# A change to a kernel

A Trainium2 kernel in raw Bass. Each change is traced through the code before it is run; then its result is given, and at the end why.

## The inputs

From the reference program:

~~~python
D_MODEL = 1024
BATCH = 1
SEQ = 512
DEPTH = 1
CHUNK = 64
EPS = 1e-6
GMLP_BLOCK = 128
GMLP_GROUPS = 4
GMLP_GROUP_DIM = 128
GMLP_WIDTH = GMLP_GROUPS * GMLP_GROUP_DIM
HG_HEADS = 8
HG_DK = 128
HG_DV = D_MODEL // HG_HEADS
HG_WIDTH = HG_HEADS * HG_DK
HG_VWIDTH = HG_HEADS * HG_DV
N_BRANCH = 2
D_FF = 4 * D_MODEL
IN_SPLITS = (GMLP_WIDTH, GMLP_WIDTH, HG_WIDTH, HG_WIDTH, HG_VWIDTH, HG_VWIDTH, D_MODEL, D_MODEL)
IN_COLS = sum(IN_SPLITS)
DEPTH_2 = 2
N_EVEN = (DEPTH_2 + 1) // 2
N_ODD = DEPTH_2 // 2
D_FF_2 = 2816
N_MOD = 9
ATT_HEADS = 4
ATT_QK_DIM = 64
ATT_V_DIM = 2 * ATT_QK_DIM
QK_COLS = ATT_HEADS * 2 * ATT_QK_DIM
ATT_WIDTH = ATT_HEADS * ATT_V_DIM
Q_BLOCK = 128
POOL_WINDOWS = (2, 4, 8, 16)
POOL_GROUPS = len(POOL_WINDOWS)
POOL_WIDTH = D_MODEL // 2
POOL_GROUP_DIM = POOL_WIDTH // POOL_GROUPS
AB_IN_WIDTH = 2 * QK_COLS + ATT_WIDTH + POOL_WIDTH
MIX_WIDTH = ATT_WIDTH + POOL_WIDTH
CONV_WIDTH = D_MODEL
CONV_K = 3
_drawn_inputs = setup_inputs
def setup_inputs(seed=0):
    out = dict(first_inputs(seed))
    for name, value in second_inputs(seed + 1).items():
        if name != "x":
            out[name + "_2"] = value
    return out
def setup_inputs(seed=0):
    import zlib
    import numpy as np
    out = dict(_drawn_inputs(seed))
    spreads = {}
    factors = {'gmlp_ln_g': 2.988,
     'gmlp_ln_b': 7.623,
     'hg_norm_g': 2.676,
     'qk_norm_g_2': 8.0,
     'lambda_q1_2': 64.0,
     'lambda_k1_2': 200.0,
     'lambda_q2_2': 4.299,
     'lambda_k2_2': 2.82,
     'subln_g_2': 2.913}
    for name, (base, spread) in spreads.items():
        noise = np.random.default_rng([zlib.crc32(name.encode()), seed]).standard_normal(out[name].shape)
        drawn = base * np.exp(spread * noise) if base else spread * noise
        out[name] = __import__('jax').numpy.asarray(drawn.astype(out[name].dtype))
    for name, factor in factors.items():
        out[name] = (out[name] * factor).astype(out[name].dtype)
    return out
~~~

## The kernel

This version passes the check below. Parts that the changes do not touch are left out, as marked.

~~~python
from contextlib import ExitStack
import concourse.bass as bass
from concourse import mybir
F32 = mybir.dt.float32
F32R = mybir.dt.float32r
I32 = mybir.dt.int32
U8 = mybir.dt.uint8
ALU = mybir.AluOpType
ACT = mybir.ActivationFunctionType
AX = mybir.AxisListType
ds = bass.ds
P = 128
EPS = 1e-6
class Steps:
    def __init__(self, sem, names, reps=1, base=0):
        self.sem, self.names, self.base, self.per = sem, list(names), base, len(names)
        assert len(set(self.names)) == self.per
        self.end = base + reps * self.per
        self.place = {n: k for k, n in enumerate(self.names)}
        self.cursor = 0
    def one(self, name):
        assert self.names[self.cursor % self.per] == name, (name, self.names[self.cursor % self.per])
        self.cursor += 1
        return 1
    def after(self, name, i=0):
        k = self.base + self.place[name] + 1
        return k + i * self.per if isinstance(i, int) else i * self.per + k
    def before(self, i=0):
        return self.base + i * self.per if isinstance(i, int) else i * self.per + self.base
def at(reg, stride, const):
    return reg * stride + const
def hybrid_two_block_kernel(
# ... lines 33 to 37 left out
):
    _, S, D = x.shape
    DK = D // P
    NT = S // P
    PAN = 2 * P
    UNIT = DK * PAN
    GW = gmlp_ln_g.shape[1]
    FF = w_ff1.shape[2]
    FFG = FF // D
    FF2 = ffn_wg_2.shape[3]
    PAIRS = D // PAN
    HALVES = [64, 32, 16, 8, 4, 2, 1]
    LV = len(HALVES)
    MODS = w_ada_2.shape[2] // P
    AQ = w_ada_2.shape[2] // FFG
    AC = AQ // P
    LAM_INIT = 0.8 - 0.6 * 1.0
    WIN = (2, 4, 8, 16)
    ZU, ZV = 0, GW
    ZQ, ZF, ZI, ZO, GA, GB = (2 * GW + k * D for k in range(6))
    U_HG = 0
    U_GM = U_HG + 4 * PAIRS
    U_MIX = U_GM + 4
    U_OUT = U_MIX + 4 * PAIRS
    U_FF = U_OUT + 4
    u = U_FF + 8 * FFG
    GROUPS = []
# ... lines 65 to 68 left out
    U_FFN = {}
    U_AB = U_ABO = U_C = U_CO = 0
# ... lines 71 to 80 left out
    U_END = u
    assert U_END % 2 == 0
    ctx = ExitStack()
    with ctx:
        cursor = [(nc.sbuf_usable_end - nc.sbuf_bytes_remaining + 31) // 32 * 32]
        def sb(name, shape, dt, offset=None):
            size = {F32: 4, F32R: 4, I32: 4, U8: 1}[dt]
            for n in shape[1:]:
                size *= n
            if offset is None:
                offset = cursor[0]
                cursor[0] = (offset + size + 31) // 32 * 32
            return nc.alloc_sbuf_tensor_at(name, shape, dt, offset=offset)
        def sem(name):
            return ctx.enter_context(nc.semaphore(name))
# ... lines 96 to 99 left out
        a_hi = sb("a_hi", [P, DK, S], F32R)
        a_lo = sb("a_lo", [P, DK, S], F32R)
# ... lines 102 to 112 left out
        mod = sb("mod", [P, 2, MODS], F32)
        b_cols = sb("b_cols", [P, 2, MODS], F32)
# ... lines 115 to 117 left out
        c_act = sb("c_act", [P, DK], F32)
# ... lines 119 to 123 left out
        KB = 1024
        def ar(name, shape, dt, kb):
            return sb(name, shape, dt, arena + kb * KB)
# ... lines 127 to 130 left out
        b_hi = ar("b_hi", [P, DK, S], F32R, 48)
        b_lo = ar("b_lo", [P, DK, S], F32R, 64)
# ... lines 133 to 148 left out
        def level_scores(v):
            if v == LV:
                return pm[:, 0:2, :].rearrange("p b (t n) -> p (b t) n", n=P)
            return pm[:, (v + 2) % 4, :].rearrange("p (t n) -> p t n", n=P // 2)
        def per_head(buf):
            return buf[:, :, :].rearrange("p a n -> p (a n)")[:, 0:2 * 768].rearrange("p (h n) -> p h n", h=2)
# ... lines 155 to 164 left out
        ada_in = ar("ada_in", [P, 2, AQ], F32, 0)
        ada_acc = ar("ada_acc", [P, 2, AQ], F32, 18)
        ada_tr = ar("ada_tr", [P, AQ], F32, 37)
        ada_red = ar("ada_red", [P, 2, AQ // 32], F32, 47)
# ... lines 169 to 179 left out
        po = ctx.enter_context(nc.psum_tensor("po", [P, 2, 2, S], F32))
        pm = ctx.enter_context(nc.psum_tensor("pm", [P, 4, S], F32))
# ... lines 182 to 189 left out
        ada_landed = [sem("ada_landed0"), sem("ada_landed1")]
        gm_landed = sem("gm_landed")
        at_landed = sem("at_landed")
        stored = [sem("stored0"), sem("stored1")]
        s_pre_pe, s_pre_dve, s_pre_act = sem("pre_pe"), sem("pre_dve"), sem("pre_act")
        s_n_act, s_n_dve, s_n_pe = sem("norm_act"), sem("norm_dve"), sem("norm_pe")
        s_r_act, s_r_dve = sem("gates_act"), sem("gates_dve")
        s_h_act, s_h_dve, s_h_pe = sem("hg_act"), sem("hg_dve"), sem("hg_pe")
        s_g_act, s_g_dve, s_g_pe = sem("gm_act"), sem("gm_dve"), sem("gm_pe")
        s_m_act, s_m_dve = sem("mix_act"), sem("mix_dve")
        s_f_act, s_f_dve, s_f_pe, s_ada = sem("ff_act"), sem("ff_dve"), sem("ff_pe"), sem("ada_dve")
        s_mods = sem("mods")
        s_w_act, s_w_dve = sem("ffn_act"), sem("ffn_dve")
        s_a_act, s_a_dve, s_a_pe = sem("at_act"), sem("at_dve"), sem("at_pe")
        s_c_act, s_c_dve = sem("cv_act"), sem("cv_dve")
        s_o_pe, s_o_dve = sem("out_pe"), sem("out_dve")
        pre_pe = Steps(s_pre_pe, ["vec", "b0", "b1"] + [f"x{k}" for k in range(DK)])
        pre_dve = Steps(s_pre_dve, ["zero", "vec", "b0", "b1", "c1", "c2", "c3"] + [f"x{k}" for k in range(DK)])
        pre_act = Steps(s_pre_act, ["ec"])
        NORMS = ["mix", "ffn", "final", "00", "01", "02", "10", "11", "12"]
        norm_act, norm_dve, norm_pe = {}, {}, {}
# ... lines 211 to 243 left out
        gm_dve = Steps(s_g_dve, ["wz"] + [f"bn{t}" for t in range(NT)] + [f"ag{t}" for t in range(NT)]
                       + [f"n{t}" for t in range(NT)] + [f"g{t}" for t in range(NT)] + [f"b{t}" for t in range(NT)]
                       + [f"{n}{g}" for g in range(4) for n in ("mb", "mu", "dl")])
        gm_pe = Steps(s_g_pe, ["ws", "mix"])
        mix_act = Steps(s_m_act, ["mh"], reps=PAIRS)
        mix_dve = Steps(s_m_dve, ["m", "ml"], reps=PAIRS, base=1)
        ff_act = Steps(s_f_act, [f"hi{v}" for v in range(4)], reps=FFG)
        ff_dve = Steps(s_f_dve, [f"{n}{v}" for v in range(4) for n in ("hid", "lo")], reps=FFG, base=1)
        ff_pe = Steps(s_f_pe, ["mod"], reps=FFG, base=1)
        names = [f"a{k}{l}" for k in range(DK) for l in range(2)]
        names += ["tr0", "rd0", "tr1", "rd1", "mod"]
        ada = Steps(s_ada, names, reps=FFG, base=len(names))
        mods = Steps(s_mods, [f"{n}{l}{j}" for l in range(2) for j in range(3) for n in ("gain", "gate")] + ["sub8"])
        ffn_act, ffn_dve = {}, {}
        ba, bd = 0, 1
        for l in range(2):
            for j in range(2):
                for g, n in enumerate(GROUPS):
                    ffn_act[l, j, g] = Steps(s_w_act, ["hi"], reps=n // 2, base=ba)
                    ffn_dve[l, j, g] = Steps(s_w_dve, ["lo"], reps=n // 2, base=bd)
                    ba, bd = ffn_act[l, j, g].end, ffn_dve[l, j, g].end
        TILES = [(h, i) for h in range(4) for i in range(NT)]
# ... lines 266 to 300 left out
        C_MIX, C_FFN, C_FINAL, C_NG, C_CONV, C_PS, C_C, C_SUB, C_HG, C_QG = 0, 8, 16, 24, 72, 96, 100, 108, 109, 110
        def norm_cols(name):
            plain = {"mix": C_MIX, "ffn": C_FFN, "final": C_FINAL}
            if name in plain:
                return cols[:, plain[name]:plain[name] + DK], zero8[:, :]
            l, j = int(name[0]), int(name[1])
            return mgain[:, 3 * l + j, :], mod[:, l, 3 * j * DK:(3 * j + 1) * DK]
        AHEAD = [8, 12, 17, 22, 27, 32, 37, 42, 51, 55, 59]
# ... lines 309 to 312 left out
        def taken(eng, un, banks=2):
            s = un % 2
            eng.wait_ge(out_taken[s], un - s + 2 + banks)
        def wait_x(eng, name, k):
            if name == "mix":
                eng.wait_ge(s_pre_dve, pre_dve.after(f"x{k}"))
            elif name == "00":
                eng.wait_ge(s_n_dve, norm_dve["final"].after(f"x{k}"))
            else:
                taken(eng, x_unit[name] + k // 2, k % 2 + 1)
        block = ctx.enter_context(nc.Block())
        @block.sync
        def _(sp):
# ... lines 326 to 342 left out
            def load(slot, free, src):
                if free is not None:
                    sp.wait_ge(split_done, free)
                kc = src.shape[1]
                dst = w_raw[:, slot, 0:kc * PAN].rearrange("p (k n) -> p k n", k=kc)
                sp.dma_start(dst, src).then_inc(raw_landed[slot], 16)
            def view(w):
                return w.rearrange("(k p) n -> p k n", p=P)
# ... lines 351 to 362 left out
            def square(w, u0, n=4):
                v = view(w)
                with sp.Fori(0, n // 2) as i:
                    for k in range(2):
                        load(k, at(i, 4, 2 * (u0 + k) - 2), v[:, :, ds(i * 2 * PAN + k * PAN, PAN)])
# ... lines 368 to 370 left out
            with sp.Fori(0, FFG) as g:
                for k in range(4):
                    load(k % 2, at(g, 16, 2 * (U_FF + k) - 2), wf1[:, :, ds(g * D + k * PAN, PAN)])
                for k in range(4):
                    load(k % 2, at(g, 16, 2 * (U_FF + 4 + k) - 2),
                         wf2[ds(g, 1), :, :, k * PAN:(k + 1) * PAN].rearrange("g p k n -> p (g k) n"))
            def ffn(l, j):
                vg, vu = view(ffn_wg_2[l, j]), view(ffn_wu_2[l, j])
                r0 = 0
                for g, n in enumerate(GROUPS):
                    u0 = U_FFN[l, j, g]
                    with sp.Fori(0, n // 2) as i:
                        load(0, at(i, 4, 2 * u0 - 2), vg[:, :, ds(i * PAN + r0, PAN)])
                        load(1, at(i, 4, 2 * u0), vu[:, :, ds(i * PAN + r0, PAN)])
                    square(ffn_wd_2[l, j, r0:r0 + n * P, :], u0 + n)
                    r0 += n * P
# ... lines 387 to 404 left out
        def _(pool):
# ... lines 406 to 417 left out
            pool.wait_ge(consts_ready, 8)
            pool.iota(xor_i[:, :], pattern=[[0, P]], base=0, channel_multiplier=1).then_inc(consts_ready, 1)
            pool.iota(col_i[:, :], pattern=[[1, P]], base=0, channel_multiplier=0).then_inc(consts_ready, 1)
            pool.iota(dif_i[:, :], pattern=[[1, P]], base=0, channel_multiplier=-1).then_inc(consts_ready, 1)
            pool.memset(zero8[:, :], 0.0).then_inc(consts_ready, 1)
            pool.memset(eps_col[:, :], EPS).then_inc(consts_ready, 1)
            pool.memset(one_col[:, :], 1.0).then_inc(consts_ready, 1)
            def split(s, landed, free, first):
                pool.wait_ge(raw_landed[s], landed)
                if free is not None:
                    pool.wait_ge(chunk_done, free)
                pool.wait_ge(consts_ready, 14)
                pool.tensor_tensor(w_hi[:, s, :], w_raw[:, s, :], zero8[:, 0:1].to_broadcast([P, UNIT]), ALU.add)\
                    .then_inc(split_done, 1)
                pool.wait_ge(split_done, first)
                pool.tensor_tensor(w_lo[:, s, :], w_raw[:, s, :], w_hi[:, s, :].bitcast(F32),
                                   ALU.subtract).then_inc(split_done, 1)
# ... lines 435 to 440 left out
        def _(pe):
            def product(slot, un, kc, hi, lo, wait_k=None):
                pe.wait_ge(split_done, at(un, 2, 2))
                pe.wait_ge(out_taken[slot], at(un, 1, 2 - slot))
                order = [(k, b) for k in range(kc) for b in range(2)]
                if wait_k is None:
                    order = [(k, b) for b in range(2) for k in range(kc)]
                for k, b in order:
                    if wait_k is not None and b == 0:
                        wait_k(k)
                    wh = w_hi[:, slot, k * PAN + b * P:k * PAN + (b + 1) * P]
                    wl = w_lo[:, slot, k * PAN + b * P:k * PAN + (b + 1) * P]
                    o = po[:, slot, b, :]
                    pe.matmul(o, wh, hi[:, k, :], start=(k == 0), stop=False)
                    pe.matmul(o, wh, lo[:, k, :], start=False, stop=False)
                    mm = pe.matmul(o, wl, hi[:, k, :], start=False, stop=(k == kc - 1))
                    if k == kc - 1:
                        mm.then_inc(chunk_done, 1)
            def product_tokens(slot, un, wait_k=None):
                pe.wait_ge(split_done, at(un, 2, 2))
                pe.wait_ge(out_taken[slot], at(un, 1, 2 - slot))
                o = po[:, slot, :, :].rearrange("p b (t n) -> p (b t) n", n=PAN)
                for t in range(NT):
                    for k in range(DK):
                        if wait_k is not None and t == 0:
                            wait_k(k)
                        ah, al = a_hi[:, k, t * P:(t + 1) * P], a_lo[:, k, t * P:(t + 1) * P]
# ... lines 468 to 473 left out
            def norm_sum(name):
                pe.wait_ge(s_n_dve, norm_dve[name].after(f"add{DK - 3}"))
                pe.matmul(pm[:, 0, :], ones[:, :], ssq[:, :], start=True, stop=False)
                for k in (DK - 2, DK - 1):
                    pe.wait_ge(s_n_act, norm_act[name].after(f"sq{k}"))
                    mm = pe.matmul(pm[:, 0, :], ones[:, :], sq[:, k % 2, :], start=False, stop=(k == DK - 1))
                mm.then_inc(s_n_pe, norm_pe[name].one("sum"))
            def normed(name):
                return lambda k: pe.wait_ge(s_n_dve, norm_dve[name].after(f"lo{k}"))
            pe.wait_ge(consts_ready, 14)
            pe.wait_ge(s_pre_dve, pre_dve.after("zero"))
# ... lines 485 to 500 left out
            def sixteenth(slot, un, tokens, j):
                if j == 0:
                    pe.wait_ge(split_done, at(un, 2, 2))
                    pe.wait_ge(out_taken[slot], at(un, 1, 2 - slot))
                if tokens:
                    o = po[:, slot, :, :].rearrange("p b (t n) -> p (b t) n", n=PAN)
# ... lines 507 to 527 left out
            def pair(p, tokens):
                u0 = p * 4 + (U_HG + 4)
                def ahead(j0, j1):
                    for j in range(j0, j1):
                        m = j // 16
                        sixteenth(m % 2, u0 + m, m in tokens, j % 16)
                ahead(0, AHEAD[0])
                for n, v in enumerate([LV] + list(range(LV))):
                    if v == LV:
                        pe.wait_ge(s_h_dve, hg_dve.before(p))
                        pe.wait_ge(s_r_act, fr_act.after("qc", p))
                    else:
# ... lines 540 to 581 left out
            pe.wait_ge(gm_landed, 4 * 16)
            pe.wait_ge(s_h_dve, hg_dve.end)
            for g in range(4):
                mm = pe.transpose(pm[:, 0, g * P:(g + 1) * P], gm_in[:, 0, g * P:(g + 1) * P], ident[:, :])
# ... lines 586 to 592 left out
            with pe.Fori(0, PAIRS) as i:
                u0 = i * 4 + U_MIX
                product(0, u0, DK, a_hi, a_lo)
                product(1, u0 + 1, GW // P, d_hi, d_lo,
                        lambda k: pe.wait_ge(s_g_dve, gm_dve.after(f"dl{k}")))
                product(0, u0 + 2, DK, a_hi, a_lo)
                product(1, u0 + 3, DK, c_hi, c_lo)
            def down(u0, kc, wait_k):
                with pe.Fori(0, 2) as i:
                    for v in range(2):
                        product(v, i * 2 + u0 + v, kc, b_hi, b_lo, wait_k if v == 0 else None)
            down(U_OUT, DK, lambda k: pe.wait_ge(s_m_dve, mix_dve.after("ml", k // 2)))
            norm_sum("ffn")
            with pe.Fori(0, FFG) as g:
                u0 = g * 8 + U_FF
                for v in range(4):
                    product(v % 2, u0 + v, DK, a_hi, a_lo, normed("ffn") if v == 0 else None)
                for v in range(4):
                    product(v % 2, u0 + 4 + v, DK, b_hi, b_lo,
                            (lambda k: pe.wait_ge(s_f_dve, ff_dve.after(f"lo{k // 2}", g))) if v == 0 else None)
                pe.wait_ge(s_ada, ada.after("rd1", g))
                pe.wait_ge(masks_ready, LV + 4 + 17)
                for r in range(4):
                    mm = pe.matmul(pm[:, 3, 0:2 * AC].rearrange("p (l j) -> p l j", l=2), quarter_cols[:, r, :],
                                   ada_red[:, :, :].rearrange("p l (j r) -> p l j r", r=4)[:, :, :, r],
                                   start=(r == 0), stop=(r == 3))
                mm.then_inc(s_f_pe, ff_pe.one("mod"))
            norm_sum("final")
            def ffn(l, j):
                name = f"{l}{2 * j}"
                norm_sum(name)
                for g, n in enumerate(GROUPS):
                    u0 = U_FFN[l, j, g]
                    with pe.Fori(0, n // 2) as i:
                        product(0, i * 2 + u0, DK, a_hi, a_lo, normed(name) if g == 0 else None)
                        product(1, i * 2 + u0 + 1, DK, a_hi, a_lo)
                    down(u0 + n, n, lambda k: pe.wait_ge(s_w_dve, ffn_dve[l, j, g].after("lo", k // 2)))
            ffn(0, 0)
            norm_sum("01")
            def head_sum(v):
                pe.wait_ge(s_a_act, at_act.after(f"sq{v}"))
                for b in range(2):
                    mm = pe.matmul(pm[:, 2 * (v % 2) + b, :], half_ones[:, :], ev[:, v % 2, b * S:(b + 1) * S],
                                   start=True, stop=True)
                mm.then_inc(s_a_pe, at_pe.one(f"n{v}"))
# ... lines 638 to 656 left out
            def scores(n):
                h, i = TILES[n]
                if n >= 2:
                    ph, pi = TILES[n - 2]
                    pe.wait_ge(s_a_act, at_act.after(f"rso{ph}" if pi == NT - 1 else f"e1{ph}{pi}"))
                for r in range(2):
                    mm = pe.matmul(pm[:, 2 * (n % 2) + r, 0:(i + 1) * P],
                                   qk[64 * r:64 * r + 64, h, i * P:(i + 1) * P],
                                   qk[64 * r:64 * r + 64, 4 + h, 0:(i + 1) * P], start=True, stop=True)
                mm.then_inc(s_a_pe, at_pe.one(f"s{h}{i}"))
# ... lines 667 to 691 left out
            with pe.Fori(0, PAIRS // 2) as i:
                for m in range(6):
                    product(m % 2, i * 6 + U_C + m, DK, a_hi, a_lo, normed("11") if m == 0 else None)
            down(U_CO, DK, lambda k: pe.wait_ge(s_c_dve, cv_dve.after(f"lo{k // 2}0")))
            ffn(1, 1)
            for t in range(NT):
# ... lines 698 to 706 left out
        def _(act):
            def done(un):
                act.wait_ge(chunk_done, at(un, 2, 2))
            def log_exp_table():
                act.preload_act_table_set("natural_log_exp_and_others")
            def norm(name):
                na, nd = norm_act[name], norm_dve[name]
                log_exp_table()
                for k in range(DK):
                    wait_x(act, name, k)
                    if k >= 2:
                        act.wait_ge(s_n_dve, nd.after(f"add{k - 2}"))
                    act.activation(sq[:, k % 2, :], xT[:, k, :], ACT.Square).then_inc(s_n_act, na.one(f"sq{k}"))
                act.wait_ge(s_n_pe, norm_pe[name].after("sum"))
                act.activation(rstd[:, :], pm[:, 0, :], ACT.Ln, bias=eps_col[:, :], scale=1.0 / D)\
                    .then_inc(s_n_act, na.one("ln"))
                act.wait_ge(s_n_act, na.after("ln"))
                act.activation(rstd[:, :], rstd[:, :], ACT.Exp, scale=-0.5).then_inc(s_n_act, na.one("rstd"))
                if name == "final":
                    return
                shift = norm_cols(name)[1]
                for k in range(DK):
                    act.wait_ge(s_n_dve, nd.after(f"t{k}"))
                    act.activation(a_hi[:, k, :], nt[:, k % 2, :], ACT.Identity, bias=shift[:, k:k + 1])\
                        .then_inc(s_n_act, na.one(f"hi{k}"))
# ... lines 732 to 736 left out
            def flat(buf):
                return buf.rearrange("p b n -> p (b n)")
            def evac(m, p):
                s = m % 2
                done(p * 4 + (U_HG + m))
                if m == 3:
                    act.activation(zi[:, :, :], po[:, s, :, :].rearrange("p b (t n) -> p (b t) n", n=PAN), ACT.Copy)\
                        .then_inc(out_taken[s], 2)
                else:
                    act.activation((ev[:, 0, :], flat(sq[:, :, :]), zo[:, :])[m], flat(po[:, s, :, :]), ACT.Copy)\
                        .then_inc(out_taken[s], 2)
# ... lines 748 to 776 left out
            def output_gate_step(p, step):
# ... lines 778 to 781 left out
                elif step == "lo":
                    act.wait_ge(s_h_act, hg_act.after("eo", p))
                    act.activation(flat(stats[:, :, :]), flat(stats[:, :, :]), ACT.Ln, bias=one_col[:, :])\
                        .then_inc(s_h_act, hg_act.one("lo"))
                else:
                    act.wait_ge(s_h_act, hg_act.after("lo", p))
                    act.activation(flat(stats[:, :, :]), flat(stats[:, :, :]), ACT.Exp, scale=-1.0)\
                        .then_inc(s_h_act, hg_act.one("ro"))
# ... lines 790 to 905 left out
                def load_ada(k):
                    for l in range(2):
                        act.wait_ge(s_ada, ada.after(f"a{k - 1}{l}", g) if k else ada.after(f"a{DK - 1}{l}", g - 1))
                        act.dma_start(ada_in[:, l, :], w_ada_2[l, k * P:(k + 1) * P, ds(g * AQ, AQ)])\
                            .then_inc(ada_landed[l], 16)
# ... lines 911 to 924 left out
            def ffn(l, j):
                norm(f"{l}{2 * j}")
                for g, n in enumerate(GROUPS):
                    with act.Fori(0, n // 2) as i:
                        un = i * 2 + U_FFN[l, j, g]
                        done(un)
                        act.activation(ev[:, 0, :], po[:, 0, :, :].rearrange("p b n -> p (b n)"), ACT.Silu)\
                            .then_inc(out_taken[0], 2)
                        act.wait_ge(out_taken[1], un + 4)
                        act.activation(b_hi[:, ds(i * 2, 2), :].rearrange("p b n -> p (b n)"), hid[:, :], ACT.Copy)\
                            .then_inc(s_w_act, ffn_act[l, j, g].one("hi"))
# ... lines 936 to 965 left out
            def exps(n):
                h, i = TILES[n]
                N = (i + 1) * P
                act.wait_ge(s_a_dve, at_dve.after(f"nb{h}{i}"))
                if n >= 2:
                    ph, pi = TILES[n - 2]
                    act.wait_ge(s_a_pe, at_pe.after(f"t{ph}{pi}"))
                for r in range(2):
                    act.activation(pr[:, n % 2, r, 0:N], pm[:, 2 * (n % 2) + r, 0:N], ACT.Exp,
                                   bias=small[:, 8 + 2 * (n % 2) + r:9 + 2 * (n % 2) + r], scale=0.125,
                                   accum_out=small[:, 12 + 2 * (n % 2) + r:13 + 2 * (n % 2) + r])\
                        .then_inc(s_a_act, at_act.one(f"e{r}{h}{i}"))
            exps(0)
            for n, (h, i) in enumerate(TILES):
                N = (i + 1) * P
# ... lines 981 to 1009 left out
        def _(dve):
            def done(un):
                dve.wait_ge(chunk_done, at(un, 2, 2))
            def add_squares(name, chunks):
                na, nd = norm_act[name], norm_dve[name]
                for k in chunks:
                    dve.wait_ge(s_n_act, na.after(f"sq{k}"))
                    if k == 0:
                        ins = dve.tensor_copy(ssq[:, :], sq[:, 0, :])
                    else:
                        dve.wait_ge(s_n_dve, nd.after(f"add{k - 1}"))
                        ins = dve.tensor_tensor(ssq[:, :], ssq[:, :], sq[:, k % 2, :], ALU.add)
                    ins.then_inc(s_n_dve, nd.one(f"add{k}"))
            def norm(name, added=True):
                na, nd = norm_act[name], norm_dve[name]
                gain, shift = norm_cols(name)
                if not added:
                    add_squares(name, range(DK - 2))
                dve.wait_ge(s_n_act, na.after("rstd"))
                if name == "final":
                    for k in range(DK):
                        dve.scalar_tensor_tensor(xT[:, k, :], xT[:, k, :], gain[:, k:k + 1], rstd[:, :],
                                                 ALU.mult, ALU.mult).then_inc(s_n_dve, nd.one(f"x{k}"))
                    return
                def t(k):
                    if k >= 2:
                        dve.wait_ge(s_n_dve, nd.after(f"lo{k - 2}"))
                    dve.scalar_tensor_tensor(nt[:, k % 2, :], xT[:, k, :], gain[:, k:k + 1], rstd[:, :],
                                             ALU.mult, ALU.mult).then_inc(s_n_dve, nd.one(f"t{k}"))
                def lo(k):
                    dve.wait_ge(s_n_act, na.after(f"hi{k}"))
                    dve.scalar_tensor_tensor(a_lo[:, k, :], nt[:, k % 2, :], shift[:, k:k + 1],
                                             a_hi[:, k, :].bitcast(F32), ALU.add, ALU.subtract)\
                        .then_inc(s_n_dve, nd.one(f"lo{k}"))
                t(0)
                for k in range(1, DK):
                    t(k)
                    lo(k - 1)
                lo(DK - 1)
# ... lines 1049 to 1076 left out
            dve.wait_ge(s_pre_dve, pre_dve.after("c1"))
            dve.reciprocal(c_act[:, :], c_act[:, :]).then_inc(s_pre_dve, pre_dve.one("c2"))
            dve.wait_ge(s_pre_dve, pre_dve.after("c2"))
            dve.tensor_tensor(c_act[:, :], c_act[:, :], cols[:, C_C:C_C + DK], ALU.mult)\
# ... lines 1081 to 1084 left out
            def halves(buf, h):
                return buf.rearrange("p (b n) -> p b n", n=2 * h)
# ... lines 1087 to 1100 left out
            def flat(buf):
                return buf.rearrange("p b n -> p (b n)")
            def decay(p, step):
                if step == "a":
                    dve.wait_ge(out_taken[0], p * 4 + (U_HG + 4))
                    dve.scalar_tensor_tensor(ev[:, 1, :], ev[:, 0, :], -1.0, ev[:, 0, :], ALU.mult, ALU.min)\
                        .then_inc(s_r_dve, fr_dve.one("a"))
                    return
                dve.wait_ge(s_r_act, fr_act.after("l", p))
                dve.scalar_tensor_tensor(ev[:, 1, :], ev[:, 0, :], 0.0, hid[:, :], ALU.min, ALU.subtract)\
                    .then_inc(s_r_dve, fr_dve.one("lf"))
                dve.wait_ge(s_r_dve, fr_dve.after("lf", p))
                dve.tensor_tensor(ev[:, 0, :], ev[:, 1, :], ev[:, 0, :], ALU.subtract)\
                    .then_inc(s_r_dve, fr_dve.one("t"))
            def query(p):
                dve.wait_ge(s_r_act, fr_act.after("rq", p))
                dve.tensor_tensor(flat(sq[:, :, :]), flat(sq[:, :, :]), flat(po[:, 1, :, :]), ALU.mult)\
                    .then_inc(out_taken[1], 2)
            def sums(p):
                for j in range(2 * NT):
                    dve.tensor_tensor_scan(cum[:, j * P:(j + 1) * P], ones[:, :], ev[:, 1, j * P:(j + 1) * P], 0.0,
                                           ALU.mult, ALU.add).then_inc(s_r_dve, fr_dve.one(f"cum{j}"))
                cv3 = cum[:, :].rearrange("p (h n) -> p h n", h=2)
                dve.wait_ge(s_r_dve, fr_dve.after(f"cum{2 * NT - 1}", p))
                dve.tensor_tensor(small[:, 0:2].unsqueeze(2), cv3[:, :, 2 * P - 1:2 * P], cv3[:, :, 3 * P - 1:3 * P],
                                  ALU.add).then_inc(s_r_dve, fr_dve.one("T12"))
            def clear_scores():
                dve.memset(st[:, :, :], 0.0).then_inc(s_r_dve, fr_dve.one("st"))
            def exponents(v, semaphore, steps):
                h = HALVES[v]
                c3, d3 = halves(cum[:, :], h), halves(de[:, v % 2, :], h)
                n = 2 * S // (2 * h)
                mid = c3[:, :, h - 1:h].to_broadcast([P, n, h])
                dve.tensor_tensor(d3[:, :, h:2 * h], c3[:, :, h:2 * h], mid, ALU.subtract)\
                    .then_inc(semaphore, steps.one(f"Dr{v}"))
                dve.tensor_tensor(d3[:, :, 0:h], mid, c3[:, :, 0:h], ALU.subtract)\
                    .then_inc(semaphore, steps.one(f"Dl{v}"))
            def pair(p, more):
                def scores_there(v):
                    dve.wait_ge(s_h_pe, hg_pe.after(f"s{v}", p))
                    if v < LV:
                        dve.wait_ge(s_h_dve, hg_dve.after(f"cp{v - 1 if v else LV}", p))
                def keep(v):
                    if v == LV:
                        kept, mask, got = st[:, :, :], level_mask[:, v, :].unsqueeze(1), level_scores(v)
                        shape = [P, 2 * NT, P]
                    else:
                        h = HALVES[v]
                        kept = st[:, :, :].rearrange("p t (b n) -> p t b n", n=2 * h)[:, :, :, h:2 * h]
                        mask = level_mask[:, v, 0:P // 2].rearrange("p (b n) -> p b n", n=h).unsqueeze(1)
                        got = level_scores(v).rearrange("p t (b n) -> p t b n", n=h)
                        shape = [P, 2 * NT, P // (2 * h), h]
                    dve.copy_predicated(kept, mask.to_broadcast(shape), got).then_inc(s_h_dve, hg_dve.one(f"cp{v}"))
# ... lines 1154 to 1256 left out
            with dve.Fori(0, PAIRS) as i:
                u0 = i * 4 + U_MIX
                for v in range(2):
# ... lines 1260 to 1262 left out
                    if v == 0:
                        dve.wait_ge(s_m_dve, mix_dve.before(i))
                    dve.tensor_tensor(dst, ev[:, v, :], po[:, 1, :, :].rearrange("p b n -> p (b n)"), ALU.mult)\
                        .then_inc(out_taken[1], 2)
                dve.wait_ge(out_taken[1], u0 + 6)
                dve.tensor_tensor(hid[:, :], hid[:, :], ev[:, 1, :], ALU.add).then_inc(s_m_dve, mix_dve.one("m"))
                dve.wait_ge(s_m_act, mix_act.after("mh", i))
                dve.tensor_tensor(b_lo[:, ds(i * 2, 2), :].rearrange("p b n -> p (b n)"), hid[:, :],
                                  b_hi[:, ds(i * 2, 2), :].rearrange("p b n -> p (b n)").bitcast(F32),
                                  ALU.subtract).then_inc(s_m_dve, mix_dve.one("ml"))
            residual(U_OUT, then="ffn")
            norm("ffn")
            dve.memset(quarter_cols[:, :, :], 0.0).then_inc(masks_ready, 1)
            dve.wait_ge(masks_ready, LV + 5)
            for r in range(4):
                for q in range(4):
                    dve.tensor_copy(quarter_cols[32 * q:32 * q + 32, r, 32 * r:32 * r + 32],
                                    ident[32 * q:32 * q + 32, 32 * q:32 * q + 32]).then_inc(masks_ready, 1)
            with dve.Fori(0, FFG) as g:
                def add_ada(k):
                    for l in range(2):
                        dve.wait_ge(ada_landed[l], at(g, 16 * DK, 16 * (k + 1)))
                        if k == 0:
                            dve.wait_ge(s_ada, ada.after(f"tr{l}", g - 1))
                            ins = dve.tensor_scalar(ada_acc[:, l, :], ada_in[:, l, :], c_act[:, 0:1], None, ALU.mult)
                        else:
                            dve.wait_ge(s_ada, ada.after(f"a{k - 1}{l}", g))
                            ins = dve.scalar_tensor_tensor(ada_acc[:, l, :], ada_in[:, l, :], c_act[:, k:k + 1],
                                                           ada_acc[:, l, :], ALU.mult, ALU.add)
                        ins.then_inc(s_ada, ada.one(f"a{k}{l}"))
                def sum_quarters():
                    for l in range(2):
                        dve.wait_ge(s_ada, ada.after(f"a{DK - 1}{l}", g) if l == 0 else ada.after("rd0", g))
                        dve.transpose(ada_tr[:, :], ada_acc[:, l, :]).then_inc(s_ada, ada.one(f"tr{l}"))
                        dve.wait_ge(s_f_pe, ff_pe.before(g))
                        dve.wait_ge(s_ada, ada.after(f"tr{l}", g))
                        dve.tensor_reduce(ada_red[:, l, :], ada_tr[:, :].rearrange("p (b n) -> p b n", n=32),
                                          AX.X, ALU.add).then_inc(s_ada, ada.one(f"rd{l}"))
                add_ada(0)
                for k in range(DK):
                    un = g * 8 + U_FF + k
                    s = k % 2
                    if k == DK - 1:
                        sum_quarters()
                    if k < 4:
                        dve.wait_ge(out_taken[s], un + (4 - s))
                        dve.wait_ge(s_f_dve, ff_dve.after(f"lo{k - 1}", g) if k else ff_dve.before(g))
                        dve.tensor_tensor(hid[:, :], ev[:, s, :], ev[:, s, :], ALU.mult)\
                            .then_inc(s_f_dve, ff_dve.one(f"hid{k}"))
                        dve.wait_ge(s_f_act, ff_act.after(f"hi{k}", g))
                        dve.tensor_tensor(b_lo[:, 2 * k:2 * k + 2, :].rearrange("p b n -> p (b n)"), hid[:, :],
                                          b_hi[:, 2 * k:2 * k + 2, :].rearrange("p b n -> p (b n)").bitcast(F32),
                                          ALU.subtract).then_inc(s_f_dve, ff_dve.one(f"lo{k}"))
                    else:
                        done(un)
                        dve.wait_ge(out_taken[s], un + (2 - s))
                        for b in range(2):
                            c = 2 * (k - 4) + b
                            dve.tensor_tensor(xT[:, c, :], po[:, s, b, :], xT[:, c, :], ALU.add)\
                                .then_inc(out_taken[s], 1)
                    if k + 1 < DK:
                        add_ada(k + 1)
                dve.wait_ge(s_f_pe, ff_pe.after("mod", g))
                dve.tensor_tensor(mod[:, :, ds(g * AC, AC)], pm[:, 3, 0:2 * AC].rearrange("p (l j) -> p l j", l=2),
                                  b_cols[:, :, ds(g * AC, AC)], ALU.add).then_inc(s_ada, ada.one("mod"))
            dve.wait_ge(s_ada, ada.end)
            for l in range(2):
                for j in range(3):
                    m = 3 * j * DK
                    dve.scalar_tensor_tensor(mgain[:, 3 * l + j, :], mod[:, l, m + DK:m + 2 * DK], 1.0,
                                             cols[:, C_NG + (3 * l + j) * DK:C_NG + (3 * l + j + 1) * DK],
                                             ALU.add, ALU.mult).then_inc(s_mods, mods.one(f"gain{l}{j}"))
                    dve.tensor_scalar(gate[:, 3 * l + j, :], mod[:, l, m + 2 * DK:m + 3 * DK],
                                      1.0 if j == 1 else 0.5, None, ALU.mult).then_inc(s_mods, mods.one(f"gate{l}{j}"))
            dve.tensor_scalar(small[:, 5:6], cols[:, C_SUB:C_SUB + 1], 1.0 - LAM_INIT, None, ALU.mult)\
                .then_inc(s_mods, mods.one("sub8"))
            dve.wait_ge(s_mods, mods.end)
            norm("final", added=False)
            def ffn(l, j):
                norm(f"{l}{2 * j}", added=(l, j) != (0, 0))
                for g, n in enumerate(GROUPS):
                    fd, fa = ffn_dve[l, j, g], ffn_act[l, j, g]
                    with dve.Fori(0, n // 2) as i:
                        un = i * 2 + U_FFN[l, j, g]
                        done(un + 1)
                        dve.wait_ge(out_taken[0], un + 4)
                        dve.wait_ge(s_w_dve, fd.before(i))
                        dve.tensor_tensor(hid[:, :], ev[:, 0, :], po[:, 1, :, :].rearrange("p b n -> p (b n)"),
                                          ALU.mult).then_inc(out_taken[1], 2)
                        dve.wait_ge(s_w_act, fa.after("hi", i))
                        dve.tensor_tensor(b_lo[:, ds(i * 2, 2), :].rearrange("p b n -> p (b n)"), hid[:, :],
                                          b_hi[:, ds(i * 2, 2), :].rearrange("p b n -> p (b n)").bitcast(F32),
                                          ALU.subtract).then_inc(s_w_dve, fd.one("lo"))
                    last = g == len(GROUPS) - 1 and (l, j) != (1, 1)
                    residual(U_FFN[l, j, g] + n, gate[:, 3 * l + 2 * j, :],
                             {(0, 0): "01", (0, 1): "10", (1, 0): "11"}[l, j] if last else None)
            dve.wait_ge(s_n_dve, norm_dve["final"].end)
            ffn(0, 0)
            norm("01")
            for k in range(15):
                ins = dve.memset(small[:, 16 + k:17 + k], 1.0 / (k + 1))
            ins.then_inc(s_a_dve, at_dve.one("inv"))
            dve.wait_ge(at_landed, 5 * 16)
            for m in range(2):
# ... lines 1367 to 1418 left out
            def maxima(n):
                h, i = TILES[n]
                N = (i + 1) * P
# ... lines 1422 to 1427 left out
                dve.wait_ge(s_a_dve, at_dve.after(f"mk{h}{i}"))
                dve.tensor_reduce(nb, sc2, AX.X, ALU.max).then_inc(s_a_dve, at_dve.one(f"mx{h}{i}"))
                dve.wait_ge(s_a_dve, at_dve.after(f"mx{h}{i}"))
                dve.tensor_scalar(nb, nb, -0.125, None, ALU.mult).then_inc(s_a_dve, at_dve.one(f"nb{h}{i}"))
            maxima(0)
            for n, (h, i) in enumerate(TILES):
                N = (i + 1) * P
# ... lines 1435 to 1462 left out
            for it in range(PAIRS):
# ... lines 1464 to 1469 left out
                for j in range(3):
                    for b in range(2):
# ... lines 1472 to 1474 left out
                        else:
                            dve.wait_ge(s_c_dve, cv_dve.after(f"y{j - 1}{it}{b}"))
                            ins = dve.scalar_tensor_tensor(cy[:, b, :], cv[:, b, j:S + j], wcol, cy[:, b, :],
                                                           ALU.mult, ALU.add)
                        ins.then_inc(s_c_dve, cv_dve.one(f"y{j}{it}{b}"))
                done(u0 + 2)
                dve.wait_ge(s_c_dve, cv_dve.after(f"y2{it}1"))
# ... lines 1482 to 1484 left out
                dve.tensor_tensor(b_lo[:, 2 * it:2 * it + 2, :].rearrange("p b n -> p (b n)"), hid[:, :],
                                  b_hi[:, 2 * it:2 * it + 2, :].rearrange("p b n -> p (b n)").bitcast(F32),
                                  ALU.subtract).then_inc(s_c_dve, cv_dve.one(f"lo{it}0"))
            residual(U_CO, gate[:, 4, :], "12")
            ffn(1, 1)
# ... lines 1490 to 1496 left out
_INS = ["x", "w_in", "gmlp_ln_g", "gmlp_ln_b", "gmlp_ws", "gmlp_bs", "w_up_a", "hg_lb", "hg_norm_g", "w_up_b",
# ... lines 1498 to 1501 left out
_OUTS = [((1, 512, 1024), "float32")]
def kernel(**inputs):
# ... lines 1504 to 1509 left out
    for name in _INS:
        a = _np.ascontiguousarray(inputs[name])
        arrays[f"in_{name}_dram"] = a
        args.append(nc.dram_tensor(f"in_{name}_dram", a.shape, _mybir.dt.from_np(a.dtype), kind="ExternalInput").ap())
    for i, (shape, dtype) in enumerate(_OUTS):
        dt = _mybir.dt.from_np(_np.dtype(dtype))
        args.append(nc.dram_tensor(f"out_{i}_dram", shape, dt, kind="ExternalOutput").ap())
# ... lines 1517 to 1521 left out
~~~

## The check

Each version is built for the chip and then run in the instruction-level simulator with its race detector on. The run must end, and the outputs must be finite and agree with the reference within bounds. A version can fail by a data race, a semaphore race, a deadlock, NaN or inf, wrong values, a read of memory that it has not written, or a refusal by the build. The simulator fills memory that was never written with NaN and refuses most reads of bytes that still belong to an earlier tile.

## Change 1, to the kernel above

~~~diff
--- before.py
+++ after.py
@@ -198,6 +198,7 @@
         s_g_act, s_g_dve, s_g_pe = sem("gm_act"), sem("gm_dve"), sem("gm_pe")
         s_m_act, s_m_dve = sem("mix_act"), sem("mix_dve")
         s_f_act, s_f_dve, s_f_pe, s_ada = sem("ff_act"), sem("ff_dve"), sem("ff_pe"), sem("ada_dve")
+        s_asum = sem("ada_sums")
         s_mods = sem("mods")
         s_w_act, s_w_dve = sem("ffn_act"), sem("ffn_dve")
         s_a_act, s_a_dve, s_a_pe = sem("at_act"), sem("at_dve"), sem("at_pe")
@@ -250,9 +251,8 @@
         ff_act = Steps(s_f_act, [f"hi{v}" for v in range(4)], reps=FFG)
         ff_dve = Steps(s_f_dve, [f"{n}{v}" for v in range(4) for n in ("hid", "lo")], reps=FFG, base=1)
         ff_pe = Steps(s_f_pe, ["mod"], reps=FFG, base=1)
-        names = [f"a{k}{l}" for k in range(DK) for l in range(2)]
-        names += ["tr0", "rd0", "tr1", "rd1", "mod"]
-        ada = Steps(s_ada, names, reps=FFG, base=len(names))
+        ada = Steps(s_ada, [f"a{k}{l}" for k in range(DK) for l in range(2)], reps=FFG, base=2 * DK)
+        asum = Steps(s_asum, ["tr0", "rd0", "tr1", "rd1", "mod"], reps=FFG)
         mods = Steps(s_mods, [f"{n}{l}{j}" for l in range(2) for j in range(3) for n in ("gain", "gate")] + ["sub8"])
         ffn_act, ffn_dve = {}, {}
         ba, bd = 0, 1
@@ -603,21 +603,28 @@
                         product(v, i * 2 + u0 + v, kc, b_hi, b_lo, wait_k if v == 0 else None)
             down(U_OUT, DK, lambda k: pe.wait_ge(s_m_dve, mix_dve.after("ml", k // 2)))
             norm_sum("ffn")
-            with pe.Fori(0, FFG) as g:
-                u0 = g * 8 + U_FF
-                for v in range(4):
-                    product(v % 2, u0 + v, DK, a_hi, a_lo, normed("ffn") if v == 0 else None)
-                for v in range(4):
-                    product(v % 2, u0 + 4 + v, DK, b_hi, b_lo,
-                            (lambda k: pe.wait_ge(s_f_dve, ff_dve.after(f"lo{k // 2}", g))) if v == 0 else None)
-                pe.wait_ge(s_ada, ada.after("rd1", g))
+            def modulation(g):
+                pe.wait_ge(s_asum, asum.after("rd1", g))
                 pe.wait_ge(masks_ready, LV + 4 + 17)
                 for r in range(4):
                     mm = pe.matmul(pm[:, 3, 0:2 * AC].rearrange("p (l j) -> p l j", l=2), quarter_cols[:, r, :],
                                    ada_red[:, :, :].rearrange("p l (j r) -> p l j r", r=4)[:, :, :, r],
                                    start=(r == 0), stop=(r == 3))
                 mm.then_inc(s_f_pe, ff_pe.one("mod"))
+            def hidden_group(g, first=False):
+                u0 = g * 8 + U_FF
+                for v in range(4):
+                    product(v % 2, u0 + v, DK, a_hi, a_lo, normed("ffn") if first and v == 0 else None)
+                    if v == 1 and not first:
+                        modulation(g - 1)
+                for v in range(4):
+                    product(v % 2, u0 + 4 + v, DK, b_hi, b_lo,
+                            (lambda k: pe.wait_ge(s_f_dve, ff_dve.after(f"lo{k // 2}", g))) if v == 0 else None)
+            hidden_group(0, first=True)
+            with pe.Fori(1, FFG) as g:
+                hidden_group(g)
             norm_sum("final")
+            modulation(FFG - 1)
             def ffn(l, j):
                 name = f"{l}{2 * j}"
                 norm_sum(name)
@@ -1278,32 +1285,39 @@
                 for q in range(4):
                     dve.tensor_copy(quarter_cols[32 * q:32 * q + 32, r, 32 * r:32 * r + 32],
                                     ident[32 * q:32 * q + 32, 32 * q:32 * q + 32]).then_inc(masks_ready, 1)
-            with dve.Fori(0, FFG) as g:
-                def add_ada(k):
-                    for l in range(2):
-                        dve.wait_ge(ada_landed[l], at(g, 16 * DK, 16 * (k + 1)))
-                        if k == 0:
-                            dve.wait_ge(s_ada, ada.after(f"tr{l}", g - 1))
-                            ins = dve.tensor_scalar(ada_acc[:, l, :], ada_in[:, l, :], c_act[:, 0:1], None, ALU.mult)
-                        else:
-                            dve.wait_ge(s_ada, ada.after(f"a{k - 1}{l}", g))
-                            ins = dve.scalar_tensor_tensor(ada_acc[:, l, :], ada_in[:, l, :], c_act[:, k:k + 1],
-                                                           ada_acc[:, l, :], ALU.mult, ALU.add)
-                        ins.then_inc(s_ada, ada.one(f"a{k}{l}"))
-                def sum_quarters():
-                    for l in range(2):
-                        dve.wait_ge(s_ada, ada.after(f"a{DK - 1}{l}", g) if l == 0 else ada.after("rd0", g))
-                        dve.transpose(ada_tr[:, :], ada_acc[:, l, :]).then_inc(s_ada, ada.one(f"tr{l}"))
-                        dve.wait_ge(s_f_pe, ff_pe.before(g))
-                        dve.wait_ge(s_ada, ada.after(f"tr{l}", g))
-                        dve.tensor_reduce(ada_red[:, l, :], ada_tr[:, :].rearrange("p (b n) -> p b n", n=32),
-                                          AX.X, ALU.add).then_inc(s_ada, ada.one(f"rd{l}"))
-                add_ada(0)
+            def add_ada(g, k, first=False):
+                for l in range(2):
+                    dve.wait_ge(ada_landed[l], at(g, 16 * DK, 16 * (k + 1)))
+                    if k == 0:
+                        if not first:
+                            dve.wait_ge(s_asum, asum.after(f"tr{l}", g - 1))
+                        ins = dve.tensor_scalar(ada_acc[:, l, :], ada_in[:, l, :], c_act[:, 0:1], None, ALU.mult)
+                    else:
+                        dve.wait_ge(s_ada, ada.after(f"a{k - 1}{l}", g))
+                        ins = dve.scalar_tensor_tensor(ada_acc[:, l, :], ada_in[:, l, :], c_act[:, k:k + 1],
+                                                       ada_acc[:, l, :], ALU.mult, ALU.add)
+                    ins.then_inc(s_ada, ada.one(f"a{k}{l}"))
+            def sum_quarters(g, l):
+                dve.wait_ge(s_ada, ada.after(f"a{DK - 1}{l}", g))
+                if l:
+                    dve.wait_ge(s_asum, asum.after("rd0", g))
+                dve.transpose(ada_tr[:, :], ada_acc[:, l, :]).then_inc(s_asum, asum.one(f"tr{l}"))
+                dve.wait_ge(s_f_pe, ff_pe.before(g))
+                dve.wait_ge(s_asum, asum.after(f"tr{l}", g))
+                dve.tensor_reduce(ada_red[:, l, :], ada_tr[:, :].rearrange("p (b n) -> p b n", n=32),
+                                  AX.X, ALU.add).then_inc(s_asum, asum.one(f"rd{l}"))
+            def add_bias(g):
+                dve.wait_ge(s_f_pe, ff_pe.after("mod", g))
+                dve.tensor_tensor(mod[:, :, ds(g * AC, AC)], pm[:, 3, 0:2 * AC].rearrange("p (l j) -> p l j", l=2),
+                                  b_cols[:, :, ds(g * AC, AC)], ALU.add).then_inc(s_asum, asum.one("mod"))
+            def hidden_group(g, first=False, last=False):
+                if not first:
+                    sum_quarters(g - 1, 0)
+                    sum_quarters(g - 1, 1)
+                add_ada(g, 0, first)
                 for k in range(DK):
                     un = g * 8 + U_FF + k
                     s = k % 2
-                    if k == DK - 1:
-                        sum_quarters()
                     if k < 4:
                         dve.wait_ge(out_taken[s], un + (4 - s))
                         dve.wait_ge(s_f_dve, ff_dve.after(f"lo{k - 1}", g) if k else ff_dve.before(g))
@@ -1314,6 +1328,10 @@
                                           b_hi[:, 2 * k:2 * k + 2, :].rearrange("p b n -> p (b n)").bitcast(F32),
                                           ALU.subtract).then_inc(s_f_dve, ff_dve.one(f"lo{k}"))
                     else:
+                        if last and k == DK - 1:
+                            sum_quarters(g, 0)
+                        if last and k > 4:
+                            add_squares("final", (2 * k - 10, 2 * k - 9))
                         done(un)
                         dve.wait_ge(out_taken[s], un + (2 - s))
                         for b in range(2):
@@ -1321,11 +1339,18 @@
                             dve.tensor_tensor(xT[:, c, :], po[:, s, b, :], xT[:, c, :], ALU.add)\
                                 .then_inc(out_taken[s], 1)
                     if k + 1 < DK:
-                        add_ada(k + 1)
-                dve.wait_ge(s_f_pe, ff_pe.after("mod", g))
-                dve.tensor_tensor(mod[:, :, ds(g * AC, AC)], pm[:, 3, 0:2 * AC].rearrange("p (l j) -> p l j", l=2),
-                                  b_cols[:, :, ds(g * AC, AC)], ALU.add).then_inc(s_ada, ada.one("mod"))
-            dve.wait_ge(s_ada, ada.end)
+                        add_ada(g, k + 1)
+                    if k == 2 and not first:
+                        add_bias(g - 1)
+            hidden_group(0, first=True)
+            with dve.Fori(1, FFG - 1) as g:
+                hidden_group(g)
+            hidden_group(FFG - 1, last=True)
+            sum_quarters(FFG - 1, 1)
+            norm("final")
+            add_squares("00", range(DK - 2))
+            add_bias(FFG - 1)
+            dve.wait_ge(s_asum, asum.end)
             for l in range(2):
                 for j in range(3):
                     m = 3 * j * DK
@@ -1337,9 +1362,8 @@
             dve.tensor_scalar(small[:, 5:6], cols[:, C_SUB:C_SUB + 1], 1.0 - LAM_INIT, None, ALU.mult)\
                 .then_inc(s_mods, mods.one("sub8"))
             dve.wait_ge(s_mods, mods.end)
-            norm("final", added=False)
             def ffn(l, j):
-                norm(f"{l}{2 * j}", added=(l, j) != (0, 0))
+                norm(f"{l}{2 * j}")
                 for g, n in enumerate(GROUPS):
                     fd, fa = ffn_dve[l, j, g], ffn_act[l, j, g]
                     with dve.Fori(0, n // 2) as i:
~~~

### Trace

1. Hunks in order.
- Semaphores: adds `s_asum`.
- Steps: `ada` keeps 16 names with base 16; new `asum` holds tr0, rd0, tr1, rd1, mod with base 0.
- PE: the modulation matmuls (`ada_red`, `quarter_cols` into `pm[:, 3]`) move to after product v == 1 of the next group; group 0 is peeled; `modulation(FFG - 1)` follows `norm_sum("final")`.
- DVE: `add_ada`, `sum_quarters`, `add_bias` become functions of g. Sums move to the start of the next group and the bias to after k == 2. First and last groups are peeled. The last group adds "final" squares at k = 5, 6, 7.
- DVE tail: `norm("final")` and the "00" squares come before the last bias, the wait becomes `asum.end`, and `added` is dropped from ffn.
- ACT has no hunk.

2. Constants: DK = 8, FFG = 4. `w_ada_2` has 9 * 1024 columns, so AQ = 2304 and AC = 18. No SBUF or PSUM buffer is added.

3. Do the Steps cursors hold? On DVE, group 0 calls a00 to a71 and no asum step. The loop body, traced once for g = 1 and 2, calls tr0, rd0, tr1, rd1, then mod. Group 3 calls the same five for g - 1 = 2. It then calls tr0, rd0 at k = 7, and tr1, rd1 and mod follow later. That matches the name order. Runtime increments are 4 * 5 = 20, and `asum.end` is 20.

4. Is the base of `ada` still right? ACT waits on `ada.after(f"a{DK - 1}{l}", g - 1)`, which at g = 0 is 16 + 15 - 16 = 15 for l = 0 and 16 for l = 1. Those need a seed of 16. The seeding line is left out, so this is not decided here.

5. Is `ada_tr` safe now that s_ada no longer counts rd1? `sum_quarters(g, 0)` waits only for a70(g) before its transpose overwrites `ada_tr`, which rd1(g - 1) reads. In between, `add_bias(g - 1)` waits `ff_pe.after("mod", g - 1)`, and PE reaches that matmul only after `pe.wait_ge(s_asum, asum.after("rd1", g))` for g - 1. The order is therefore carried through PE.

`ada_acc` is protected by `asum.after(f"tr{l}", g - 1)`. `ada_red` is protected by `ff_pe.before(g)` = 1 + g.

6. Is `pm[:, 3]` overwritten before the bias reads it? `asum.after("rd1", g)` is 4 + 5g. The DVE increments come in order, so for g = 1 the value 9 includes mod of group 0 as the fifth count. That closes it; the same count serves g = 2 and 3.

7. Can PE and DVE block each other in group 1? DVE first runs `sum_quarters(0, ...)`, which needs a70, a71 and `ff_pe.before(0)` = 1. PE issues products 0 and 1, waits for rd1 = 4, and then does the matmul. DVE needs that matmul only after k == 2. PE product 1 needs bank slot 1 taken from the previous group's last unit, which DVE did before group 1 began. No cycle.

8. Are the early "final" squares reachable? In group 3 on DVE, with k = 5, the order is
`add_squares("final", (2 * k - 10, 2 * k - 9))`,
then `done(un)`, the two xT additions, and then `add_ada(g, k + 1)`.
The pair is (0, 1), so the first wait is `dve.wait_ge(s_n_act, na.after("sq0"))`. By then add_ada has run for k = 0 to 5 in this group. `add_ada(3, 6)`, which raises s_ada for a60 and a61, is behind that wait on the same queue.

9. What must ACT do before sq0 of "final"? `wait_x(act, "final", 0)` asks only for the first residual unit, presumably taken at k = 4. But ACT's own queue matters. Its `load_ada(k)` does, for k = 7, g = 3:
`act.wait_ge(s_ada, ada.after(f"a{k - 1}{l}", g) ...)`.
For l = 0 that is a60: 16 + 13 + 48 = 77. After `add_ada(3, 5)` the count is 16 + 48 + 12 = 76, so ACT cannot pass this wait until DVE issues a60.

10. Could ACT's `norm("final")` stand before `load_ada(7)` of g = 3? The call sites are left out, but the kernel before the change settles it. ACT's norm is one call that, from k = 2, waits `nd.after(f"add{k - 2}")` before Square.

In the old code add0 of "final" came from `norm("final", added=False)`, after `dve.wait_ge(s_ada, ada.end)`. That needed a70 of group 3, hence `ada_landed` of 16 * 32, hence load 7 of group 3. Had `norm("final")` stood ahead of that load on ACT, the passing version would have hung. So load 7 is ahead of every "final" square on ACT.

11. Does the queue let sq0 overtake? ACT's waits are in its instruction stream, and the Trainium skill says in its PSUM page that the ScalarE and VectorE queues are strict FIFO. The load is behind its wait, and the squares are behind the load.

12. The cycle: DVE at k = 5 of group 3 waits for sq0; ACT waits for s_ada 77 before load 7; s_ada 77 is raised by `add_ada(3, 6)`, which follows DVE's wait. No other engine in the printed lines raises s_ada. PE cannot help, since it only waits for out_taken and norm steps from there. Every schedule meets this.

13. Remaining places. `norm("final")` followed by `add_squares("00", range(DK - 2))` keeps the cursor order add, x for "final" and add for "00". `normed("ffn")` being waited for only in group 0 is enough, as PE runs in order. `(g - 1) * AC` starts at 0. The buffers that share the arena later are guarded by left-out lines.

14. Weighing: the rearranged modulation path closes. The seed of s_ada and later arena reuse rest on lines left out. The early squares at k = 5 close a loop between DVE and ACT through `load_ada(7)`, certain on every schedule. The forecast is a hang in the last hidden group, before any output is stored.

Verdict before the run: it deadlocks (chance of passing: 4 in 100).

### Result

The version deadlocked.

~~~text
DeadlockException: Deadlock detected!
simulate(): machine quiescent with 41 timeline(s) still parked — deadlock:
  core 0 I-10351: parked on SemWait { wait: SyncWait { sync_type: semaphore, id: 119, ant_name: Some("norm_act"), wait_mode: sem_ge_imm, wait_value: Some(37), wait_reg: None }, receive_overhead_ns: 7 }
  core 0 I-1157: parked on SemWait { wait: SyncWait { sync_type: semaphore, id: 103, ant_name: Some("chunk_done"), wait_mode: sem_ge_reg, wait_value: None, wait_reg: Some("Pool_tmp_1144") }, receive_overhead_ns: 8 }
  core 0 I-12000: parked on SemWait { wait: SyncWait { sync_type: semaphore, id: 135, ant_name: Some("ada_dve"), wait_mode: sem_ge_reg, wait_value: None, wait_reg: Some("Activation_tmp_8551") }, receive_overhead_ns: 4 }
  core 0 I-346: parked on SemWait { wait: SyncWait { sync_type: semaphore, id: 102, ant_name: Some("split_done"), wait_mode: sem_ge_reg, wait_value: None, wait_reg: Some("SP_tmp_343") }, receive_overhead_ns: 0 }
  core 0 I-3540: parked on SemWait { wait: SyncWait { sync_type: semaphore, id: 105, ant_name: Some("out_taken1"), wait_mode: sem_ge_reg, wait_value: None, wait_reg: Some("PE_tmp_3481") }, receive_overhead_ns: 29 }
[cut]
~~~

## Trying a fix

Steps 8 to 12 found this fault. The parked `norm_act` value 37 is sq0 of "final" (18 + 18 + 1), and `ada_dve` in an Activation register fits `load_ada(7)`. The repair must issue `add_ada(3, 6)` before any wait for "final" squares.

~~~diff
--- before.py
+++ after.py
@@ -1331,6 +1331,4 @@
                         if last and k == DK - 1:
                             sum_quarters(g, 0)
-                        if last and k > 4:
-                            add_squares("final", (2 * k - 10, 2 * k - 9))
                         done(un)
                         dve.wait_ge(out_taken[s], un + (2 - s))
@@ -1341,4 +1339,6 @@
                     if k + 1 < DK:
                         add_ada(g, k + 1)
+                    if last and k > 4:
+                        add_squares("final", (2 * k - 10, 2 * k - 9))
                     if k == 2 and not first:
                         add_bias(g - 1)
~~~

At k = 5 the count reaches 78 before the first square wait, so load 7 can issue and ACT can reach sq0. Chunks 0 to 5 are taken before their squares are needed, and the add0 to add5 order stays. The left-out seed of `s_ada` and ACT's left-out lines after load 7 remain the main risks, since the hang may have hidden a fault in the tail. Chance of passing: 82 in 100.

The patched version passed the check.

The run confirms that the cycle is gone and that the changed kernel passes whole; it was not run on a chip. The patch cures the fault without an added semaphore wait. Each pair of "final" squares is now added after the residual additions of the unit that follows the pair's own, no longer before them, so (4, 5) comes after the last ones. That ACT's left-out lines after load 7 hold nothing harmful was a guess, now borne out in the simulator.

## Why change 1 failed

The rule comes from the code: a wait must not precede, on its own queue, the increment that its producer needs first. Before the change, `dve.wait_ge(s_ada, ada.end)` stood ahead of every "final" square on DVE, so each load had been allowed by then. The DMA page of the Trainium skill says that a DMA's semaphore wait happens on the issuing sequencer, so a chip would hang too (not run).

The trace in hindsight. Steps 8 to 12 decided it, and their cycle holds. Step 7 places DVE's need for the modulation matmul too late: at k == 2 DVE already waits until unit 2 is taken from `po`, and PE issues that unit's product after the matmul. Its finding of no cycle stands, as DVE raises rd1 before that wait. Step 12 also has a false clause: it says that PE only waits for out_taken and norm steps from there, but `product` also waits for `split_done`, and `modulation(FFG - 1)` waits for `s_asum`. The cycle does not rest on that clause, since none of the printed PE lines raises `s_ada`. Step 10 rested on left-out ACT call sites, but inferred the order soundly from the passing kernel, and the parked Activation wait agrees. Step 4's open seed of `s_ada` and step 13's arena reuse are settled for the simulator by the patched version, which leaves them unchanged.

To carry over. When work that waits for another engine is moved earlier in a queue, check what that engine must finish first on its own queue, including DMA loads whose buffer-free wait is met by instructions now behind the moved one.
